# A change to a kernel

A Trainium2 kernel in raw Bass. Each change is traced through the code before it is run; then its result is given, and at the end why.

## The inputs

From the reference program:

~~~python
D_MODEL = 1024
BATCH = 1
SEQ = 128
DEPTH = 1
DEC_BATCH = 1
DEC_SEQ = 1024
PAST_LEN = 256
GRID_W = 64
HEAD_DIM = 64
N_HEADS = D_MODEL // HEAD_DIM
N_KV_HEADS = N_HEADS // 4
KV_GROUP = N_HEADS // N_KV_HEADS
ROPE_THETA = 10000.0
Q_BLOCK = 128
R_DK = 128
R_HEADS = D_MODEL // R_DK
R_DV = D_MODEL // R_HEADS
CHUNK = 64
D_FF = 2816
EPS = 1e-6
ATT_W = N_HEADS * HEAD_DIM
KV_W = N_KV_HEADS * HEAD_DIM
REC_K = R_HEADS * R_DK
REC_V = R_HEADS * R_DV
IN_WIDTHS = (ATT_W, KV_W, KV_W, REC_K, REC_K, REC_K, REC_V, REC_V, D_MODEL, D_MODEL)
IN_W = sum(IN_WIDTHS)
IN_SPLITS = tuple(int(s) for s in np.cumsum(IN_WIDTHS)[:-1])
kernel_name = "hybrid_gqa_hgrn2_diffusion_step"
_drawn_inputs = setup_inputs
def setup_inputs(seed: int = 0) -> dict:
    key = jax.random.key(seed)
    ks = jax.random.split(key, 24)
    d = D_MODEL
    def nrm(k, shape, s):
        return jax.random.normal(k, shape, jnp.float32) * s
    return {
        "x_prompt": nrm(ks[0], (BATCH, SEQ, d), 1.0),
        "x_sample": nrm(ks[1], (DEC_BATCH, DEC_SEQ, d), 1.0),
        "c": nrm(ks[2], (DEC_BATCH, d), 1.0),
        "cache_k": nrm(ks[3], (DEC_BATCH, DEPTH, PAST_LEN, N_KV_HEADS, HEAD_DIM), 1.0),
        "cache_v": nrm(ks[4], (DEC_BATCH, DEPTH, PAST_LEN, N_KV_HEADS, HEAD_DIM), 1.0),
        "state_hgrn": nrm(ks[5], (DEC_BATCH, DEPTH, 2, R_HEADS, R_DK, R_DV), 0.5),
        "c_ctx": nrm(ks[6], (d,), 1.0),
        "ada_w": nrm(ks[7], (DEPTH, d, 6 * d), 0.5 * d ** -0.5),
        "ada_b": nrm(ks[8], (DEPTH, 6 * d), 0.02),
        "norm1": 1.0 + nrm(ks[9], (DEPTH, d), 0.02),
        "norm2": 1.0 + nrm(ks[10], (DEPTH, d), 0.02),
        "w_in": nrm(ks[11], (DEPTH, d, IN_W), d ** -0.5),
        "q_norm": 1.0 + nrm(ks[12], (DEPTH, HEAD_DIM), 0.02),
        "k_norm": 1.0 + nrm(ks[13], (DEPTH, HEAD_DIM), 0.02),
        "hgrn_lb_logits": nrm(ks[14], (2, DEPTH + 1, REC_K), 0.1),
        "hgrn_norm": 1.0 + nrm(ks[15], (DEPTH, R_DV), 0.02),
        "w_o": nrm(ks[16], (DEPTH, d, d), d ** -0.5),
        "w_up": nrm(ks[17], (DEPTH, d, 2 * D_FF), d ** -0.5),
        "conv_w": nrm(ks[18], (DEPTH, 3, 2 * D_FF), 3 ** -0.5),
        "conv_b": nrm(ks[19], (DEPTH, 2 * D_FF), 0.02),
        "w_down": nrm(ks[20], (DEPTH, D_FF, d), D_FF ** -0.5),
        "final_norm": 1.0 + nrm(ks[21], (d,), 0.02),
    }
def setup_inputs(seed=0):
    import zlib
    import numpy as np
    out = dict(_drawn_inputs(seed))
    spreads = {}
    factors = {'cache_k': 8.0,
     'cache_v': 8.0,
     'state_hgrn': 8.0,
     'norm1': 2.889,
     'norm2': 8.0,
     'q_norm': 8.0,
     'k_norm': 7.841,
     'hgrn_norm': 8.0,
     'conv_b': 8.0,
     'final_norm': 7.484}
    for name, (base, spread) in spreads.items():
        noise = np.random.default_rng([zlib.crc32(name.encode()), seed]).standard_normal(out[name].shape)
        drawn = base * np.exp(spread * noise) if base else spread * noise
        out[name] = __import__('jax').numpy.asarray(drawn.astype(out[name].dtype))
    for name, factor in factors.items():
        out[name] = (out[name] * factor).astype(out[name].dtype)
    return out
~~~

## The kernel

This version passes the check below. Parts that the changes do not touch are left out, as marked.

~~~python
from contextlib import ExitStack
import concourse.bass as bass
from concourse import mybir
F32 = mybir.dt.float32
F32R = mybir.dt.float32r
BF16 = mybir.dt.bfloat16
ALU = mybir.AluOpType
ACT = mybir.ActivationFunctionType
LN_EXP = "natural_log_exp_and_others"
AX_X = mybir.AxisListType.X
P = 128
D = 1024
KC = D // P
T_CTX, T_LAT = 128, 1024
T = T_CTX + T_LAT
NT = T // P
G = 384
NG = T // G
# ... lines 19 to 22 left out
CH = 64
NCH = NT
RH = 8
D_FF = 2816
FB = D_FF // P
EPS = 1e-6
# ... lines 29 to 33 left out
        self.eng, self.sem, self.base, self.n = eng, sem, base, 0
# ... lines 35 to 46 left out
def build(nc, a, outs):
    y_prompt, y_sample, out_k, out_v, out_state = outs
# ... lines 49 to 52 left out
    gate_dram = nc.dram_tensor("gate_scratch", (2, D), F32, kind="Internal").ap()
# ... lines 54 to 58 left out
    with ExitStack() as ctx:
        def sb(name, shape, dt=F32, c=ctx):
            return c.enter_context(nc.sbuf_tensor(name, shape, dt))
# ... lines 62 to 64 left out
        def sem(name):
            sems.append(nc.alloc_semaphore(name))
            return sems[-1]
        HH = sb("act_hi", [P, KC, T], F32R)
        HL = sb("act_lo", [P, KC, T], F32R)
# ... lines 70 to 72 left out
        MOD = sb("mod", [P, 48, 2])
# ... lines 74 to 80 left out
        W = (sb("w_raw", [P, 2, KC, P]), sb("w_hi", [P, 3, KC, P], F32R), sb("w_lo", [P, 3, KC, P], F32R))
# ... lines 82 to 93 left out
def phase0(nc, a, sb_, pb_, sem, W, w_in, first_units, HH, HL, ident, ones, CW, MOD, A1, A2, lb, lb1, lb1n, rgain, C2, SEL):
    with ExitStack() as ctx:
        def sb(name, shape, dt=F32):
            return ctx.enter_context(nc.sbuf_tensor(name, shape, dt))
        WR, WH, WL = W
# ... lines 99 to 104 left out
        X = sb("x0", [P, NT, D])
# ... lines 106 to 113 left out
        SS = sb("ss0", [P, NT])
        RS = sb("rs0", [P, NT])
# ... lines 116 to 127 left out
        xt_done, hf_done, hf_done_a, hi_done, lo_done = sem("xt_done"), sem("hf_done"), sem("hf_done_act"), sem("hi_done"), sem("lo_done")
        v_ch = sem("v0_chain")
        GR = [(0, 1, 0), (1, 5, 1), (5, 9, 1)]
# ... lines 131 to 133 left out
        with nc.Block() as block:
# ... lines 135 to 165 left out
            def _(act):
# ... lines 167 to 184 left out
                def scaled_part(n):
# ... lines 186 to 190 left out
                    nc.scalar.activation(HF[:, n % 3, 0:(t1 - t0) * P], xps[:, n % 4, 0:(t1 - t0) * P], ACT.Identity,
                                         scale=A1[:, j, grp:grp + 1], bias=MOD[:, j, grp:grp + 1]).then_inc(hf_done_a, 1)
# ... lines 193 to 339 left out
def phase1(nc, a, sem, W, w_in64, HH, HL, ident, ones, lb, lb1, lb1n, rgain, w_in, rec_dram, out_state, spent, MOD, A2, C2, SEL):
    with ExitStack() as ctx:
        def sb(name, shape, dt=F32):
            return ctx.enter_context(nc.sbuf_tensor(name, shape, dt))
        def pb(name, shape):
            return ctx.enter_context(nc.psum_tensor(name, shape, F32))
        WR, WH, WL = W
        S = sb("states", [P, 2, NCH + 1, P])
# ... lines 348 to 355 left out
        BB = sb("cum_log_f", [P, T])
# ... lines 357 to 360 left out
        EPSB = sb("eps_r", [P, 1])
# ... lines 362 to 377 left out
        st = [sem("r_state_f"), sem("r_state_b")]
# ... lines 379 to 399 left out
        with nc.Block() as block:
# ... lines 401 to 628 left out
            def _(act):
# ... lines 630 to 649 left out
                def gate_logs(h):
                    nc.scalar.preload_act_table_set(LN_EXP)
                    act.wait_ge(proj_out, h * PG + (NG * U_RFB + NG + C_OUT))
                    for d in range(2):
                        nc.scalar.activation(GB[:, d], SIG[:, d, :], ACT.Ln, bias=lb[:, bass.ds(h + d * RH, 1)],
                                             scale=lb1[:, bass.ds(h + d * RH, 1)]).then_inc(log_f, 1)
# ... lines 656 to 728 left out
            def _(dve):
# ... lines 730 to 747 left out
                def gates(h, behind_mod=False):
                    ch = Chain(dve, dve_ch, h * 14)
                    chunks = lambda x: x.rearrange("p (c t) -> p c t", t=P)
                    for d in range(2):
# ... lines 752 to 755 left out
                        first = chunks(BB[:, :])[:, :, d * CH:(d + 1) * CH]
# ... lines 757 to 774 left out
                def chain_states(r):
                    dve.wait_ge(s0_in, r * 32 + 32)
                    dve.wait_ge(st_store, r * 32 + 1)
                    count = [0, 0]
# ... lines 779 to 834 left out
                def scale(g):
# ... lines 836 to 847 left out
def phase2(nc, a, sem, W, w_o, HH, HL, ident, w_in, w_in64, rec_dram, mix_dram, out_k, out_v, ps, spent):
    with ExitStack() as ctx:
        def sb(name, shape, dt=F32):
            return ctx.enter_context(nc.sbuf_tensor(name, shape, dt))
        WR, W_HI, W_LO = W
        WX_HI, WX_LO = sb("w2_hi", [P, KC, P], F32R), sb("w2_lo", [P, KC, P], F32R)
        WH = [W_HI[:, 0], W_HI[:, 1], W_HI[:, 2], WX_HI[:, :, :]]
        WL = [W_LO[:, 0], W_LO[:, 1], W_LO[:, 2], WX_LO[:, :, :]]
# ... lines 856 to 878 left out
        SS, RST, NV = sb("qk_ss", [P, 15]), sb("qk_rstd", [P, 15]), sb("qk_newton", [P, 15])
# ... lines 880 to 884 left out
        EPSB = sb("eps_a", [P, 1])
        B_S, B_F, B_X, B_ST, B_PV, B_PROJ = 0, 1, 2, 3, 6, 6
# ... lines 887 to 969 left out
        with nc.Block() as block:
# ... lines 971 to 1057 left out
            def _(pool):
# ... lines 1059 to 1184 left out
                for s in range(NSTEP):
                    kv, n = step_of(s)
                    more = kv + 1 < NKV
                    late = n == 8 and more
# ... lines 1189 to 1225 left out
            def _(pe):
                X, F = ps[:, B_X, :], ps[:, B_F, :]
# ... lines 1228 to 1620 left out
            def _(dve):
# ... lines 1622 to 1700 left out
                def gate(kv):
                    dve.wait_ge(att_ok, NS * (kv + 1))
                    dve.wait_ge(za_sig, kv + 1)
                    for j in range(2):
                        nc.vector.tensor_tensor(ATT[:, j, :], ATT[:, j, :], ZA[:, j, :], ALU.mult).then_inc(za_mul, 1)
# ... lines 1706 to 1822 left out
                nc.vector.tensor_scalar(RN[:, :], RN[:, :], -1.0, 2.0, ALU.mult, ALU.add).then_inc(r_ref, 1)
# ... lines 1824 to 1828 left out
                last_low(3)
def phase3(nc, a, sem, W, HH, HL, MOD, CW, A2, w_o, w_up, w_down, ident, ones, y_prompt, y_sample, ps, x1_dram, g_dram, gate_dram):
    with ExitStack() as ctx:
# ... lines 1832 to 1838 stand in the diff
            BIG = sb("w3_units", [P, 10, KC, P], F32R, early)
            LN = sb("norm_ws", [P, 4, G], F32, early)
            Y = sb("xy", [P, 3, D], F32, early)
            XO = sb("resid_out", [P, 3, 512], F32, early)
        with ExitStack() as mid:
            XL = sb("sums_lo", [P, KC, T], F32R, mid)
# ... lines 1845 to 1870 stand in the diff
        OUT = [(0, 2 * Q - 1), (2 * Q - 1, T)]
        SLOT_H = [WH[:, 2, K1], WH[:, 2, K2], WX[:, 0], WH[:, 0, K1], WH[:, 0, K2], WH[:, 1, K1], WH[:, 1, K2]]
        SLOT_L = [WL[:, 2, K1], WL[:, 2, K2], WX[:, 1], WL[:, 0, K1], WL[:, 0, K2], WL[:, 1, K1], WL[:, 1, K2]]
# ... lines 1874 to 1879 left out
        xt_done, xt_out = sem("o_xt_done"), sem("o_xt_out")
        o_done, res_ok = sem("o_proj_done"), sem("o_res_ok")
        l_sq, acc_ok, ss_done, ss_sqrt, rs_ok = sem("o_sq_ok"), sem("o_acc_ok"), sem("o_ss_done"), sem("o_ss_sqrt"), sem("o_rs_ok")
        pre_ok, hi_ok, lo_ok = sem("o_pre_ok"), sem("o_hi_ok"), sem("o_lo_ok")
# ... lines 1884 to 1887 left out
        up_done, up_out = sem("f_up_done"), sem("f_up_out")
# ... lines 1889 to 1893 left out
        prod, act_ev, dve_ev = sem("f_product"), sem("f_act_taken"), sem("f_dve_taken")
        cen, taps, silu_ok, g_ok = sem("f_centre"), sem("f_taps"), sem("f_silu_ok"), sem("f_g_ok")
        g_st = [sem(f"f_g_store{p}") for p in range(2)]
        wd_in = [sem(f"d_w_in{i}") for i in range(2)]
        wd_hi, wd_ok = sem("d_w_hi"), sem("d_w_ok")
# ... lines 1899 to 1905 stand in the diff
        F = FB - 1
        ND = NG * FB
        SETS = [(7, 0), (2, 3), (4, 6), (1, 5)]
        OH = [WH[:, 0], WH[:, 1], WH[:, 2]] + [BIG[:, i] for i in range(5)]
        OL = [WL[:, 0], WL[:, 1], WL[:, 2]] + [BIG[:, 5 + i] for i in range(5)]
# ... lines 1911 to 1913 left out
        TURNS = [("x", t) for t in range(6)] + [("o", t) for t in range(3)] + [("x", t) for t in range(6, 9)] + [("o", t) for t in range(3, 9)]
        TURN_AT = {u: 2 * i for i, u in enumerate(TURNS)}
        def x_rows(t):
            return a["x_prompt"][0] if t == 0 else a["x_sample"][0, (t - 1) * P:t * P, :]
        with nc.Block() as block:
            @block.sync
            def _(sp):
# ... lines 1921 to 1969 left out
                def load_wd(d):
                    if d >= 2:
                        sp.wait_ge(wd_ok, d - 1)
                    sp.dma_start(WDR[d % 2], w_down[d % FB]).then_inc(wd_in[d % 2], 16)
                def load_g(d):
                    g, f = divmod(d, FB)
                    if d >= 3:
                        sp.wait_ge(gd_ok, d - 2)
                    if d == F:
                        for p in range(2):
                            sp.wait_ge(g_st[p], 16 * FB + 1)
                    sp.dma_start(GR[:, d % 3, :], g_dram[f][:, g * G:(g + 1) * G]).then_inc(g_in[d % 3], 16)
                def load_x1(t):
# ... lines 1983 to 1991 stand in the diff
                load_wd(0)
                load_wd(1)
                store_g(FB - 2, 1, 2 * (FB - 2) + C_G + 2)
                store_g(FB - 1, 0, 2 * (FB - 2) + C_G + 3)
                for p in range(2):
                    sp.wait_ge(g_st[p], 16 * F + 1)
# ... lines 1998 to 2029 stand in the diff
                    if j >= 5:
                        pool.wait_ge(o_raw[j % 3], 16)
                    nc.gpsimd.tensor_copy(OH[j], WR[j % 3]).then_inc(o_hi, 1)
                    pool.wait_ge(o_hi, j - 2)
                    nc.gpsimd.tensor_tensor(OL[j], WR[j % 3], OH[j].bitcast(F32), ALU.subtract).then_inc(o_split, 1)
                def split_first(s):
                    pool.wait_ge(raw_in[s], 16)
                    pool.wait_ge(o_done, 2 * KC + s + 1)
                    nc.gpsimd.tensor_copy(WH[:, s], W_RAW[:, s]).then_inc(w_first_hi, 1)
                    pool.wait_ge(w_first_hi, s + 1)
                    nc.gpsimd.tensor_tensor(WL[:, s], W_RAW[:, s], WH[:, s].bitcast(F32), ALU.subtract).then_inc(w_first, 1)
# ... lines 2041 to 2056 left out
                def low(i, done):
                    pool.wait_ge(w_hi, done)
                    nc.gpsimd.tensor_tensor(SLOT_L[i], SRC[i], SLOT_H[i].bitcast(F32), ALU.subtract).then_inc(w_ok[i], 1)
                def weights(f, sums, his, ahead):
                    for s in range(2):
                        pool.wait_ge(raw_in[s], ahead)
                    nc.gpsimd.tensor_tensor(ST[:, 0], W_RAW[:, 1, K1], W_RAW[:, 1, K2], ALU.add).then_inc(w_sum, 1)
                    nc.gpsimd.tensor_tensor(ST[:, 2], W_RAW[:, 0, K1], W_RAW[:, 1, K1], ALU.subtract).then_inc(w_sum, 1)
                    pool.wait_ge(w_sum, sums + 1)
                    nc.gpsimd.tensor_tensor(ST[:, 1], ST[:, 0], W_RAW[:, 0, K1], ALU.subtract).then_inc(w_sum, 1)
                    low(0, his + 1)
                    low(1, his + 2)
                    pool.wait_ge(w_ok[1], f)
# ... lines 2070 to 2082 stand in the diff
                    n = KC * g + j
                    if n < 2:
                        pe.sem_inc(o_done, 1)
# ... lines 2086 to 2090 left out
                    for k in range(KC):
                        m = three_pass(nc, ps[:, B_OUT + n % 4, 0:G], OH[j][:, k], OL[j][:, k],
                                       HH[:, k, g * G:(g + 1) * G], HL[:, k, g * G:(g + 1) * G], k, k == KC - 1)
# ... lines 2094 to 2151 left out
                def product(p, i, bank, adds):
                    hi, lo = sums(p, i)
                    out = ps[:, bank, 0:Q]
# ... lines 2155 to 2158 left out
                    m.then_inc(prod, 1)
                def piece(f, p, g, first=False):
                    def weight(i):
# ... lines 2162 to 2172 stand in the diff
                    pe.wait_ge(dve_ev, 5 * g + 3)
                    product(p, 2, 3, False)
                    weight(3)
                    pe.wait_ge(dve_ev, 5 * g + 1)
                    if first:
# ... lines 2178 to 2180 left out
                    pe.wait_ge(act_ev, 2 * g + (C_A + 1))
                    product(p, 4, p, True)
                    weight(5)
                    pe.wait_ge(dve_ev, 5 * g + 5)
                    product(p, 5, 6, False)
                    weight(6)
# ... lines 2187 to 2223 stand in the diff
                def x_out(t):
                    for q in range(2):
                        n = TURN_AT["x", t] + q
                        act.wait_ge(xt_done, n + 1)
                        nc.scalar.activation(X1[:, 4 * q:4 * q + 4, t * P:(t + 1) * P], ps[:, B_XT + n % 3, :].rearrange("p (j c) -> p j c", j=4), ACT.Copy).then_inc(xt_out, 1)
                def rows_out(t):
                    for q in range(2):
                        n, m = TURN_AT["o", t] + q, 2 * t + q
                        act.wait_ge(xt_done, n + 1)
# ... lines 2233 to 2249 left out
                def normed_hi(g, j):
                    act.wait_ge(pre_ok, KC * g + j + 1)
                    for t0, t1, grp in split_groups(g):
                        nc.scalar.activation(HH[:, j, t0:t1], X1[:, j, t0:t1], ACT.Identity, bias=MOD[:, 24 + j, grp:grp + 1])
                        m = nc.scalar.activation(X1[:, j, t0:t1], X1[:, j, t0:t1], ACT.Identity, bias=MOD[:, 24 + j, grp:grp + 1])
                    m.then_inc(hi_ok, 1)
# ... lines 2256 to 2273 left out
                def up_first(n):
                    s, g = FIRST[n]
                    act.wait_ge(up_done, n + 1)
                    nc.scalar.activation(U[:, s, g * G:(g + 1) * G], ps[:, n % UP_BANKS, 0:G], ACT.Copy).then_inc(up_out, 1)
                def sum_high(p, i):
                    act.wait_ge(sum_ok[p], (3, 2, 4)[i])
                    rows, cols = ((K2, N2[p]), (K1, N2[p]), (K2, N1[p]))[i]
                    nc.scalar.activation(BXH[:, i, :, p * Q:(p + 1) * Q], X1[:, rows, cols], ACT.Copy).then_inc(sum_hi[p], 1)
                def last_sum_high(p):
                    act.wait_ge(up_done, 4 + 2 * p)
                    act.wait_ge(sum_ok[p], 4)
# ... lines 2285 to 2290 stand in the diff
                def silu(q_p, done):
                    act.wait_ge(taps, done)
                    c0, c1 = OUT[q_p]
                    nc.scalar.activation(C[:, 0, c0:c1], C[:, 0, c0:c1], ACT.Silu).then_inc(silu_ok, 1)
                def high(i, sums, landed):
# ... lines 2296 to 2299 left out
                    nc.scalar.activation(SLOT_H[i], SRC[i], ACT.Copy).then_inc(w_hi, 1)
                for t in range(6, NT):
                    rows_out(t)
# ... lines 2303 to 2338 stand in the diff
                    act.wait_ge(dve_ev, 5 * g + C_D)
                    act.wait_ge(act_ev, 2 * g + C_A)
                    centre(1 - p, before, 0, g + C_G)
                    centre(1 - p, before, 1, g + C_G)
                    act.wait_ge(prod, 7 * g + (C_P + 1))
                    nc.scalar.activation(TMP[:, p, :], ps[:, p, 0:Q], ACT.Copy).then_inc(act_ev, 1)
                    def next_high(i):
                        if more and p == 1:
# ... lines 2347 to 2353 stand in the diff
                    act.wait_ge(prod, 7 * g + (C_P + 5))
                    act.wait_ge(g_ok, g + (C_G + 1))
                    nc.scalar.activation(U[:, 0, N1[p]], ps[:, p, 0:Q], ACT.Copy).then_inc(act_ev, 1)
                    for i in range(4, 7):
                        next_high(i)
                with act.Fori(0, FB - 2) as r:
                    taken(r, 0, True)
                    taken(r, 1, True)
# ... lines 2362 to 2385 stand in the diff
                gated_high(1)
                act.wait_ge(dve_ev, C_D + 10 * F)
# ... lines 2388 to 2402 stand in the diff
                dve.sem_inc(dve_ev, C_D)
                dve.sem_inc(g_ok, C_G)
                for p in range(2):
                    dve.sem_inc(g_st[p], 1)
                def residual(g, j):
                    n = KC * g + j
                    if j == 0:
                        dve.wait_ge(xt_out, TURN_AT["x", 3 * g + 2] + 2)
# ... lines 2411 to 2431 left out
                def token_sums(p):
                    h11, h12, h21, h22 = X1[:, K1, N1[p]], X1[:, K1, N2[p]], X1[:, K2, N1[p]], X1[:, K2, N2[p]]
                    dve.wait_ge(lo_ok, 16 + 8 * p)
                    nc.vector.tensor_tensor(h11, h12, h11, ALU.subtract).then_inc(sum_ok[p], 1)
                    nc.vector.tensor_tensor(h12, h22, h12, ALU.subtract).then_inc(sum_ok[p], 1)
                    dve.wait_ge(sum_ok[p], 1)
                    nc.vector.tensor_tensor(h22, h22, h11, ALU.subtract).then_inc(sum_ok[p], 1)
                    dve.wait_ge(sum_ok[p], 3)
                    nc.vector.tensor_tensor(h21, h21, h22, ALU.subtract).then_inc(sum_ok[p], 1)
                def sums_low(p):
                    for n, i in enumerate((1, 0, 2)):
# ... lines 2443 to 2446 left out
                        nc.vector.tensor_tensor(XL[:, rows, cols], X1[:, rows, cols], BXH[:, i, :, p * Q:(p + 1) * Q].bitcast(F32), ALU.subtract).then_inc(sum_lo[p], 1)
                def last_sum_low(p):
                    dve.wait_ge(sum_hi[p], 4)
                    dve.wait_ge(up_done, 4 + 2 * p)
                    nc.vector.tensor_tensor(HL[:, K1, N2[p]], X1[:, K1, N1[p]], HH[:, K1, N2[p]].bitcast(F32), ALU.subtract).then_inc(sum_lo[p], 1)
                def tap(p, f, s, k):
                    c0, c1 = OUT[p]
                    for r0, r1 in RANGES:
                        t0, t1 = max(c0, r0 + (k == 0)), min(c1, r1 - (k == 2))
                        if t0 < t1:
# ... lines 2457 to 2476 stand in the diff
                    dve.wait_ge(g_st[p], stored)
                    c0, c1 = OUT[p]
                    nc.vector.tensor_tensor(GF[:, c0:c1], C[:, 0, c0:c1], C[:, 1, c0:c1], ALU.mult).then_inc(g_ok, 1)
# ... lines 2480 to 2485 left out
                            for i in {3: (0,), 4: (1, 2), 5: (3, 4), 6: (5, 6), 7: (7, 8)}[j]:
                                normed(g - 1, i)
                token_sums(0)
# ... lines 2489 to 2564 stand in the diff
def shape_constants():
    import numpy as np
    s, t = np.arange(P)[:, None], np.arange(P)[None, :]
    half = t[:, 0:CH]
    mask = np.concatenate([np.where(t < CH, s >= t, s <= t), np.where(s < CH, s <= half, s - CH >= half)], axis=1).astype(np.float32)
    half, grid_w = HEAD // 2, 64
    inv = (1.0 / (10000.0 ** (np.arange(0, half, 2, dtype=np.float32) / np.float32(half)))).astype(np.float32)
# ... lines 2572 to 2576 left out
def kernel(**inputs):
# ... lines 2578 to 2587 left out
    outs = [nc.dram_tensor(f"out_{i}", s, F32, kind="ExternalOutput").ap() for i, s in enumerate(_OUTS)]
# ... lines 2589 to 2591 left out
~~~

## The check

Each version is built for the chip and then run in the instruction-level simulator with its race detector on. The run must end, and the outputs must be finite and agree with the reference within bounds. A version can fail by a data race, a semaphore race, a deadlock, NaN or inf, wrong values, a read of memory that it has not written, or a refusal by the build. The simulator fills memory that was never written with NaN and refuses most reads of bytes that still belong to an earlier tile.

## Change 1, to the kernel above

~~~diff
--- before.py
+++ after.py
@@ -1832,7 +1832,7 @@
         def sb(name, shape, dt=F32, c=ctx):
             return c.enter_context(nc.sbuf_tensor(name, shape, dt))
         W_RAW, WH, WL = W
-        SS, RS, EPSB = sb("ss5", [P, NT]), sb("rs5", [P, NT]), sb("eps5", [P, 1])
+        SS, RS, EPSB = sb("ss5", [P, NT + 1]), sb("rs5", [P, NT]), sb("eps5", [P, 1])
         Q = T // 4
         with ExitStack() as early:
             X1 = sb("resid_t", [P, KC, T], F32, early)
@@ -1845,26 +1845,24 @@
             BXH = sb("sums_hi", [P, 3, 4, 2 * Q], F32R, mid)
             U = sb("up", [P, 2, T], F32, mid)
             WX = sb("w3_seventh", [P, 2, 4, P], F32R, mid)
+            TMP = sb("products", [P, 4, Q], F32, mid)
+            GF = sb("gated", [P, T], F32, mid)
             ST = sb("w3_sums", [P, 3, 4, P], F32, mid)
             C = sb("conv", [P, 2, T], F32, mid)
-            GF = sb("gated", [P, T], F32, mid)
-            TMP = sb("products", [P, 4, Q], F32, mid)
         with ExitStack() as late:
             Y2 = sb("y_rows", [P, 3, D], F32, late)
             FN = sb("final_gain", [P, D], F32, late)
             G2B = sb("gate_rows", [P, 2, D], F32, late)
-            ZB = sb("gated_down", [P, D], F32, late)
-            JK = sb("junk5", [P, D], F32, late)
-            sb("pad5", [P, 4 * Q * 8 - 8 * D], F32, late)
-            sb("pad6", [P, 3 * 4 * 2 * Q + 2 * T + 8 * P], F32, late)
+            ZB = sb("gated_down", [P, 3, D], F32, late)
+            sb("pad6", [P, 3 * 4 * 2 * Q + 2 * T + 8 * P + 4 * Q + T], F32, late)
             GR = sb("gated_raw", [P, 3, G], F32, late)
         SQ, ACC, RSB = LN[:, 0:2, :], LN[:, 2, :], LN[:, 3, :]
         WX_RAW = XO[:, 0:2, :].rearrange("p a (k c) -> p (a k) c", c=P)
         WR = [W_RAW[:, 0], W_RAW[:, 1], WX_RAW]
-        GHL = BXH[:, 0].rearrange("p k t -> p (k t)").rearrange("p (r a t) -> p r a t", r=3, a=2)
+        GHL = BXH[:, 0:2].rearrange("p i k t -> p (i k t)").rearrange("p (r a t) -> p r a t", a=2, t=G)
         WDR = [W_RAW[:, i].rearrange("p k c -> p (k c)") for i in range(2)]
-        WDH = [WH[:, i].rearrange("p k c -> p (k c)") for i in (2, 0, 1)]
-        WDL = [WL[:, i].rearrange("p k c -> p (k c)") for i in (2, 0, 1)]
+        WDH = [WH[:, i].rearrange("p k c -> p (k c)") for i in (2, 0, 1)] + [HH[:, 0, 0:D]]
+        WDL = [WL[:, i].rearrange("p k c -> p (k c)") for i in (2, 0, 1)] + [HL[:, 0, 0:D]]
         K1, K2 = slice(0, 4), slice(4, 8)
         N1 = [slice(2 * Q * p, 2 * Q * p + Q) for p in range(2)]
         N2 = [slice(2 * Q * p + Q, 2 * Q * p + 2 * Q) for p in range(2)]
@@ -1899,7 +1897,7 @@
         g_in = [sem(f"d_g_in{i}") for i in range(3)]
         gd_hi, gd_ok, d_done, tile_done, z_out = sem("d_g_hi"), sem("d_g_ok"), sem("d_done"), sem("d_tile_done"), sem("d_z_out")
         fn_in, x1_in = sem("y_gain_in"), [sem(f"y_x1_in{i}") for i in range(3)]
-        z_mul, z_add, sq, root, rs, yo = sem("y_mul"), sem("y_add"), sem("y_sq"), sem("y_root"), sem("y_rs"), sem("y_out")
+        z_seven, z_add, sq, sq_last, root, rs, yo = sem("y_add_seven"), sem("y_add"), sem("y_sq"), sem("y_sq_last"), sem("y_root"), sem("y_rs"), sem("y_out")
         st = [sem(f"y_store{i}") for i in range(3)]
         eps_ok = sem("y_eps_ok")
         C_A, C_D, C_P, C_G = 3, 6, 1, 2
@@ -1983,9 +1981,9 @@
                     if t >= 3:
                         sp.wait_ge(st[t % 3], 16 * (t // 3))
                     sp.dma_start(Y2[:, t % 3, :], x1_dram[t]).then_inc(x1_in[t % 3], 16)
-                def store_y(t):
-                    sp.wait_ge(yo, t + 1)
-                    sp.dma_start(y_prompt[0] if t == 0 else y_sample[0, (t - 1) * P:t * P, :], Y2[:, t % 3, :]).then_inc(st[t % 3], 16)
+                def store_y(t, made, cols=slice(0, D)):
+                    sp.wait_ge(yo, made)
+                    sp.dma_start(y_prompt[0][:, cols] if t == 0 else y_sample[0, (t - 1) * P:t * P, cols], Y2[:, t % 3, cols]).then_inc(st[t % 3], 16)
                 store_g(FB - 3, 1, 2 * (FB - 3) + C_G + 2)
                 store_g(FB - 2, 0, 2 * (FB - 3) + C_G + 3)
                 sp.wait_ge(w_ok[5], F)
@@ -1998,32 +1996,34 @@
                 sp.wait_ge(w_ok[6], F)
                 for d in range(3):
                     load_g(d)
+                for d in range(2, 4):
+                    load_wd(d)
+                    load_g(d + 1)
                 store_g(FB - 1, 1, 2 * (FB - 1) + C_G + 2)
                 sp.wait_ge(prod, C_P + 14 * F)
                 sp.wait_ge(gate_st, 32)
                 for i in range(3):
                     sp.wait_ge(x1_st[i], 96)
-                for d in range(2, ND):
+                for d in range(4, ND):
                     load_wd(d)
-                    if d >= 3:
+                    if d >= 5:
                         load_g(d)
                     if d == 6:
                         sp.dma_start(FN[:, :], a["final_norm"].partition_broadcast(P)).then_inc(fn_in, 16)
-                        for g in range(2):
-                            sp.dma_start(G2B[:, g, :], gate_dram[g].partition_broadcast(P)).then_inc(fn_in, 16)
-                        for t in range(3):
-                            load_x1(t)
-                    for g in range(1, NG):
-                        if d == FB * g + 8:
-                            for i in range(3):
-                                store_y(3 * (g - 1) + i)
-                        if d == FB * g + 12:
-                            for i in range(3):
-                                load_x1(3 * g + i)
-                for t in range(NT - 3, NT):
-                    store_y(t)
+                    if 7 <= d < 9:
+                        sp.dma_start(G2B[:, d - 7, :], gate_dram[d - 7].partition_broadcast(P)).then_inc(fn_in, 16)
+                    g, f = divmod(d, FB)
+                    if g and f == 9:
+                        for i in range(3):
+                            store_y(3 * (g - 1) + i, 3 * (g - 1) + i + 1)
+                    if 12 <= f < 15:
+                        load_x1(3 * g + f - 12)
+                store_y(6, 7)
+                store_y(8, 8, slice(0, 512))
+                store_y(8, 9, slice(512, D))
+                store_y(7, 10)
                 for i in range(3):
-                    sp.wait_ge(st[i], 16 * (NT // 3))
+                    sp.wait_ge(st[i], 64 if i == 2 else 48)
             @block.gpsimd
             def _(pool):
                 def split_unit(j):
@@ -2070,13 +2070,16 @@
                     nc.gpsimd.tensor_tensor(ST[:, 1], W_RAW[:, 0, K2], ST[:, 1], ALU.subtract).then_inc(w_sum, 1)
                     for i in range(2, 7):
                         low(i, his + i + 1)
-                pool.wait_ge(pre_ok, KC * NG)
+                pool.wait_ge(xt_done, TURN_AT["x", NT - 1] + 2)
                 weights(1, 0, 0, 32)
                 with pool.Fori(0, FB - 2) as r:
                     weights(r + 2, r * 4 + 4, r * 7 + 7, r * 16 + 48)
                 for d in range(ND):
                     pool.wait_ge(wd_hi, d + 1)
-                    nc.gpsimd.tensor_tensor(WDL[d % 3], WDR[d % 2], WDH[d % 3].bitcast(F32), ALU.subtract).then_inc(wd_ok, 1)
+                    nc.gpsimd.tensor_tensor(WDL[d % 4], WDR[d % 2], WDH[d % 4].bitcast(F32), ALU.subtract).then_inc(wd_ok, 1)
+                pool.wait_ge(z_out, 16)
+                pool.wait_ge(x1_in[1], 48)
+                nc.gpsimd.tensor_tensor(Y2[:, 1, :], Y2[:, 1, :], ZB[:, 1, :], ALU.add).then_inc(z_seven, 1)
             @block.tensor
             def _(pe):
                 def out_group(g, j):
@@ -2162,11 +2165,15 @@
                         if p == 0:
                             pe.wait_ge(w_ok[i], f)
                     weight(0)
+                    if first and p == 0:
+                        pe.wait_ge(up_out, 4)
+                        pe.wait_ge(xt_out, 2 * len(TURNS))
                     pe.wait_ge(act_ev, 2 * g + 1)
                     product(p, 0, p, False)
                     weight(1)
                     pe.wait_ge(dve_ev, 5 * g + 2)
                     if first:
+                        pe.wait_ge(up_out, 6)
                         pe.wait_ge(sum_lo[p], 2)
                     product(p, 1, 2, False)
                     weight(2)
@@ -2187,37 +2194,49 @@
                     pe.wait_ge(dve_ev, 5 * g + (C_D + 3))
                     product(p, 6, 4 + p, True)
                 pe.sem_inc(prod, C_P)
-                pe.wait_ge(up_out, 6)
-                pe.wait_ge(xt_out, 2 * len(TURNS))
                 for p in range(2):
                     piece(1, p, p, True)
                 with pe.Fori(1, FB - 1) as r:
                     for p in range(2):
                         piece(r + 1, p, r * 2 + p)
-                for d in range(ND):
-                    g, f = divmod(d, FB)
+                def down_data(d):
                     pe.wait_ge(wd_ok, d + 1)
                     pe.wait_ge(gd_ok, d + 1)
+                def down_bank_free(n):
+                    if n < 3:
+                        pe.wait_ge(act_ev, C_A + 4 * F)
+                        pe.wait_ge(dve_ev, C_D + 10 * F - 5 + (0, 2, 4)[n])
+                    elif n == 3:
+                        pe.wait_ge(dve_ev, C_D + 10 * F)
+                    else:
+                        pe.wait_ge(z_out, 2 * (n - 4) + 2)
+                def down(d, i, half):
+                    g, f = divmod(d, FB)
+                    out = ps[:, SETS[(3 * g + i) % 4][half], :]
+                    cols = slice(half * 512, half * 512 + 512)
+                    gh, gl = (GHL[:, d % 4, b, i * P:(i + 1) * P] for b in range(2))
+                    nc.tensor.matmul(out, gh, WDH[d % 4][:, cols], start=(f == 0), stop=False)
+                    nc.tensor.matmul(out, gl, WDH[d % 4][:, cols], start=False, stop=False)
+                    return nc.tensor.matmul(out, gh, WDL[d % 4][:, cols], start=False, stop=(f == F))
+                for d in range(ND - 3):
+                    g, f = divmod(d, FB)
+                    down_data(d)
                     for i in range(3):
-                        n = 3 * g + i
                         if f == 0:
-                            if g == 0:
-                                pe.wait_ge(act_ev, C_A + 4 * F)
-                                pe.wait_ge(dve_ev, C_D + 10 * F - 5 + (0, 2, 4)[i])
-                            elif n == 3:
-                                pe.wait_ge(dve_ev, C_D + 10 * F)
-                            else:
-                                pe.wait_ge(z_out, 2 * (n - 4) + 2)
+                            down_bank_free(3 * g + i)
                         for half in range(2):
-                            out = ps[:, SETS[n % 4][half], :]
-                            cols = slice(half * 512, half * 512 + 512)
-                            gh, gl = (GHL[:, d % 3, b, i * P:(i + 1) * P] for b in range(2))
-                            nc.tensor.matmul(out, gh, WDH[d % 3][:, cols], start=(f == 0), stop=False)
-                            nc.tensor.matmul(out, gl, WDH[d % 3][:, cols], start=False, stop=False)
-                            m = nc.tensor.matmul(out, gh, WDL[d % 3][:, cols], start=False, stop=(f == F))
+                            m = down(d, i, half)
                         if f == F and i < 2:
                             m.then_inc(tile_done, 1)
                     m.then_inc(d_done, 1)
+                for i in range(3):
+                    for half in range(2):
+                        for d in range(ND - 3, ND):
+                            if i == 0 and half == 0:
+                                down_data(d)
+                            m = down(d, i, half)
+                        if half or i == 2:
+                            m.then_inc(tile_done, 1)
             @block.scalar
             def _(act):
                 act.sem_inc(act_ev, C_A)
@@ -2285,6 +2304,7 @@
                     nc.scalar.activation(HH[:, K1, N2[p]], X1[:, K1, N1[p]], ACT.Copy).then_inc(sum_hi[p], 1)
                 def centre(q_p, f, s, free):
                     c0, c1 = OUT[q_p]
+                    act.wait_ge(up_out, 6 if q_p else 4)
                     act.wait_ge(g_ok, free)
                     nc.scalar.activation(C[:, s, c0:c1], U[:, s, c0:c1], ACT.Identity, scale=CW[:, 1, bass.ds(f + s * FB, 1)],
                                          bias=CW[:, 3, bass.ds(f + s * FB, 1)]).then_inc(cen, 1)
@@ -2303,36 +2323,35 @@
                 root_mean(2)
                 act.wait_ge(o_done, KC * NG)
                 up_first(0)
+                for j in range(4):
+                    normed_hi(2, j)
+                up_first(1)
+                for j in range(4, KC):
+                    normed_hi(2, j)
+                up_first(2)
                 sum_high(0, 1)
                 sum_high(0, 0)
-                sum_high(0, 2)
-                for j in range(KC):
-                    normed_hi(2, j)
-                    if j == 3:
-                        up_first(1)
-                up_first(2)
                 high(0, 0, 32)
                 high(1, 0, 32)
                 high(2, 0, 32)
                 up_first(3)
+                sum_high(0, 2)
                 last_sum_high(0)
                 for i in range(3):
                     act.wait_ge(x1_st[i], 96)
-                act.wait_ge(up_out, 4)
                 centre(0, 0, 0, C_G)
                 centre(0, 0, 1, C_G)
                 up_first(4)
                 high(3, 0, 32)
                 high(4, 0, 32)
-                sum_high(1, 1)
-                sum_high(1, 0)
-                sum_high(1, 2)
-                silu(0, 4)
                 up_first(5)
                 high(5, 0, 32)
                 high(6, 0, 32)
+                sum_high(1, 1)
+                sum_high(1, 0)
+                silu(0, 4)
+                sum_high(1, 2)
                 last_sum_high(1)
-                act.wait_ge(up_out, 6)
                 def taken(r, p, more):
                     g = r * 2 + p
                     before = r if p == 0 else r + 1
@@ -2347,7 +2366,7 @@
                             act.wait_ge(prod, 7 * g + (C_P + i + 1))
                             high(i, r * 4 + 4, r * 16 + 48)
                     next_high(0)
-                    silu(1 - p, r * 12 + (11 if p == 0 else 16))
+                    silu(1 - p, r * 12 + (10 if p == 0 else 16))
                     next_high(1)
                     next_high(2)
                     next_high(3)
@@ -2362,24 +2381,31 @@
                 taken(FB - 2, 0, False)
                 taken(FB - 2, 1, False)
                 def down_high(d):
-                    if d < 3:
-                        act.wait_ge(prod, C_P + 14 * F - 7 + (3, 5, 7)[d])
+                    if d < 4:
+                        act.wait_ge(prod, C_P + 14 * F - 7 + (3, 5, 7, 7)[d])
                     else:
-                        act.wait_ge(d_done, d - 2)
+                        act.wait_ge(d_done, d - 3)
                     act.wait_ge(wd_in[d % 2], 16 * (d // 2 + 1))
-                    nc.scalar.activation(WDH[d % 3], WDR[d % 2], ACT.Copy).then_inc(wd_hi, 1)
+                    nc.scalar.activation(WDH[d % 4], WDR[d % 2], ACT.Copy).then_inc(wd_hi, 1)
                 def gated_high(d):
-                    if d < 3:
-                        act.wait_ge(prod, C_P + 14 * F - 7 + 2)
+                    if d < 4:
+                        act.wait_ge(prod, C_P + 14 * F - 7 + (2, 2, 2, 3)[d])
                     else:
-                        act.wait_ge(d_done, d - 2)
+                        act.wait_ge(d_done, d - 3)
                     act.wait_ge(g_in[d % 3], 16 * (d // 3 + 1))
-                    nc.scalar.activation(GHL[:, d % 3, 0, :], GR[:, d % 3, :], ACT.Copy).then_inc(gd_hi, 1)
+                    nc.scalar.activation(GHL[:, d % 4, 0, :], GR[:, d % 3, :], ACT.Copy).then_inc(gd_hi, 1)
                 def mean_root(t):
-                    act.wait_ge(z_add, 2 * t + 2)
-                    nc.scalar.activation(JK[:, :], Y2[:, t % 3, :], ACT.Square, accum_out=SS[:, t:t + 1]).then_inc(sq, 1)
+                    if t == 7:
+                        act.wait_ge(z_seven, 1)
+                    else:
+                        act.wait_ge(z_add, 2 * t + 2)
+                    nc.scalar.activation(ZB[:, t % 3, :], Y2[:, t % 3, :], ACT.Square, accum_out=SS[:, t:t + 1]).then_inc(sq, 1)
                     act.wait_ge(sq, t + 1)
                     nc.scalar.activation(RS[:, t:t + 1], SS[:, t:t + 1], ACT.Sqrt, scale=1.0 / D, bias=EPSB[:, 0:1]).then_inc(root, 1)
+                def last_square(half):
+                    cols = slice(half * 512, half * 512 + 512)
+                    act.wait_ge(z_add, 15 + half)
+                    nc.scalar.activation(ZB[:, 2, cols], Y2[:, 2, cols], ACT.Square, accum_out=SS[:, 8 + half:9 + half]).then_inc(sq_last, 1)
                 down_high(0)
                 down_high(1)
                 gated_high(0)
@@ -2388,15 +2414,21 @@
                 act.wait_ge(act_ev, C_A + 4 * F)
                 centre(1, F, 0, 2 * F + C_G)
                 centre(1, F, 1, 2 * F + C_G)
-                silu(1, 12 * F + 11)
-                for d in range(2, ND):
+                down_high(2)
+                gated_high(2)
+                silu(1, 12 * F + 10)
+                for d in range(3, ND):
                     down_high(d)
                     gated_high(d)
                     g, f = divmod(d, FB)
                     if g and 4 <= f < 7:
                         mean_root(3 * (g - 1) + f - 4)
-                for t in range(NT - 3, NT):
-                    mean_root(t)
+                mean_root(6)
+                last_square(0)
+                mean_root(7)
+                last_square(1)
+                act.wait_ge(sq_last, 3)
+                nc.scalar.activation(RS[:, 8:9], SS[:, 9:10], ACT.Sqrt, scale=1.0 / D, bias=SS[:, 8:9]).then_inc(root, 1)
             @block.vector
             def _(dve):
                 nc.vector.memset(EPSB[:, :], EPS).then_inc(eps_ok, 1)
@@ -2457,20 +2489,16 @@
                             c = C[:, s, t0:t1]
                             nc.vector.scalar_tensor_tensor(c, U[:, s, t0 + k - 1:t1 + k - 1], CW[:, k, bass.ds(f + s * FB, 1)],
                                                            c, ALU.mult, ALU.add).then_inc(taps, 1)
+                def first_tap(p, f, s, centres):
+                    dve.wait_ge(cen, centres + s + 1)
+                    tap(p, f, s, 0)
+                def last_tap(p, f, s, count):
+                    dve.wait_ge(taps, count + (2 - p) * (2 * s + 1))
+                    tap(p, f, s, 2)
                 def conv(p, f, count, centres):
-                    if p == 0:
-                        for s in range(2):
-                            dve.wait_ge(cen, centres + s + 1)
-                            tap(0, f, s, 0)
-                            dve.wait_ge(taps, count + 4 * s + 2)
-                            tap(0, f, s, 2)
-                    else:
-                        for s in range(2):
-                            dve.wait_ge(cen, centres + s + 1)
-                            tap(1, f, s, 0)
-                        for s in range(2):
-                            dve.wait_ge(taps, count + s + 1)
-                            tap(1, f, s, 2)
+                    for s in range(2):
+                        first_tap(p, f, s, centres)
+                        last_tap(p, f, s, count)
                 def gate(p, count, silus, stored):
                     dve.wait_ge(taps, count)
                     dve.wait_ge(silu_ok, silus)
@@ -2489,76 +2517,121 @@
                 inverse_root(2)
                 for j in range(KC + 1):
                     normed(2, j)
+                token_sums(1)
                 sums_low(0)
-                token_sums(1)
                 last_sum_low(0)
                 conv(0, 0, 0, 0)
+                gate(0, 8, 1, 1)
                 sums_low(1)
-                gate(0, 8, 1, 1)
                 last_sum_low(1)
-                def taken(r, p):
+                def taken(r, p, conv_first):
                     g = r * 2 + p
+                    q = 1 - p
                     before = r if p == 0 else r + 1
                     base = r * 12 + 8 if p == 0 else r * 12 + 12
-                    conv(1 - p, before, base, g * 2 + 2)
+                    if conv_first:
+                        first_tap(q, before, 0, g * 2 + 2)
+                        last_tap(q, before, 0, base)
                     dve.wait_ge(prod, 7 * g + (C_P + 2))
                     dve.wait_ge(act_ev, 2 * g + (C_A + 1))
                     nc.vector.tensor_tensor(TMP[:, 2, :], ps[:, 2, 0:Q], TMP[:, p, :], ALU.add).then_inc(dve_ev, 1)
-                    gate(1 - p, r * 12 + (12 if p == 0 else 20), g + 2, before * 16 + 1)
+                    if conv_first:
+                        first_tap(q, before, 1, g * 2 + 2)
                     dve.wait_ge(prod, 7 * g + (C_P + 3))
                     dve.wait_ge(dve_ev, 5 * g + (C_D + 1))
                     nc.vector.tensor_tensor(TMP[:, 3, :], ps[:, 3, 0:Q], TMP[:, 2, :], ALU.add).then_inc(dve_ev, 1)
+                    if conv_first:
+                        last_tap(q, before, 1, base)
                     dve.wait_ge(prod, 7 * g + (C_P + 4))
                     dve.wait_ge(dve_ev, 5 * g + (C_D + 2))
                     nc.vector.tensor_tensor(U[:, 1, N2[p]], ps[:, 4 + p, 0:Q], TMP[:, 3, :], ALU.add).then_inc(dve_ev, 1)
+                    if not conv_first:
+                        conv(q, before, base, g * 2 + 2)
+                    gate(q, r * 12 + (12 if p == 0 else 20), g + 2, before * 16 + 1)
                     dve.wait_ge(prod, 7 * g + (C_P + 6))
                     nc.vector.tensor_tensor(U[:, 1, N1[p]], ps[:, 6, 0:Q], TMP[:, 3, :], ALU.add).then_inc(dve_ev, 1)
                     dve.wait_ge(prod, 7 * g + (C_P + 7))
                     nc.vector.tensor_tensor(U[:, 0, N2[p]], ps[:, 4 + p, 0:Q], TMP[:, 2, :], ALU.add).then_inc(dve_ev, 1)
-                with dve.Fori(0, FB - 1) as r:
-                    taken(r, 0)
-                    taken(r, 1)
+                taken(0, 0, True)
+                taken(0, 1, True)
+                with dve.Fori(1, FB - 1) as r:
+                    taken(r, 0, True)
+                    taken(r, 1, True)
                 def gated_low(d):
                     dve.wait_ge(gd_hi, d + 1)
-                    nc.vector.tensor_tensor(GHL[:, d % 3, 1, :], GR[:, d % 3, :], GHL[:, d % 3, 0, :].bitcast(F32), ALU.subtract).then_inc(gd_ok, 1)
-                def residual_rows(t):
+                    nc.vector.tensor_tensor(GHL[:, d % 4, 1, :], GR[:, d % 3, :], GHL[:, d % 4, 0, :].bitcast(F32), ALU.subtract).then_inc(gd_ok, 1)
+                def z_rows(t, half):
                     g, i = divmod(t, 3)
-                    if i < 2:
-                        dve.wait_ge(tile_done, 2 * g + i + 1)
-                    else:
-                        dve.wait_ge(d_done, FB * (g + 1))
-                    if t == 0:
-                        dve.wait_ge(fn_in, 48)
-                    if t:
-                        dve.wait_ge(z_add, 2 * t)
-                    dve.wait_ge(x1_in[i], 16 * (g + 1))
-                    for half in range(2):
-                        cols = slice(half * 512, half * 512 + 512)
-                        nc.vector.tensor_tensor(ZB[:, cols], ps[:, SETS[t % 4][half], :], G2B[:, 1 if t else 0, cols], ALU.mult).then_inc(z_out, 1)
-                    for half in range(2):
-                        cols = slice(half * 512, half * 512 + 512)
-                        dve.wait_ge(z_out, 2 * t + half + 1)
-                        nc.vector.tensor_tensor(Y2[:, i, cols], Y2[:, i, cols], ZB[:, cols], ALU.add).then_inc(z_add, 1)
-                def normed_rows(t):
+                    if half == 0:
+                        if t == 8:
+                            dve.wait_ge(tile_done, 7)
+                        elif i == 2:
+                            dve.wait_ge(d_done, FB * (g + 1))
+                        else:
+                            dve.wait_ge(tile_done, 2 * g + i + 1)
+                        if t == 0:
+                            dve.wait_ge(fn_in, 48)
+                        if t >= 3:
+                            dve.wait_ge(sq, t - 2)
+                    elif t == 8:
+                        dve.wait_ge(tile_done, 8)
+                    cols = slice(half * 512, half * 512 + 512)
+                    nc.vector.tensor_tensor(ZB[:, i, cols], ps[:, SETS[t % 4][half], :], G2B[:, 1 if t else 0, cols], ALU.mult).then_inc(z_out, 1)
+                def add_rows(t, half):
+                    i = t % 3
+                    cols = slice(half * 512, half * 512 + 512)
+                    dve.wait_ge(z_out, 2 * t + half + 1)
+                    dve.wait_ge(x1_in[i], 16 * (t // 3 + 1))
+                    nc.vector.tensor_tensor(Y2[:, i, cols], Y2[:, i, cols], ZB[:, i, cols], ALU.add).then_inc(z_add, 1)
+                def normed_rows(t, made, halves=(slice(0, D),)):
                     dve.wait_ge(root, t + 1)
                     nc.vector.reciprocal(RS[:, t:t + 1], RS[:, t:t + 1]).then_inc(rs, 1)
-                    dve.wait_ge(rs, t + 1)
-                    nc.vector.scalar_tensor_tensor(Y2[:, t % 3, :], Y2[:, t % 3, :], RS[:, t:t + 1], FN[:, :], ALU.mult, ALU.mult).then_inc(yo, 1)
+                    dve.wait_ge(rs, made)
+                    for cols in halves:
+                        nc.vector.scalar_tensor_tensor(Y2[:, t % 3, cols], Y2[:, t % 3, cols], RS[:, t:t + 1], FN[:, cols], ALU.mult, ALU.mult).then_inc(yo, 1)
                 gated_low(0)
                 gated_low(1)
                 conv(1, F, 12 * F + 8, 4 * F + 2)
+                gated_low(2)
                 gate(1, 12 * F + 12, 2 * F + 2, 16 * F + 1)
-                for d in range(2, ND):
+                for d in range(3, ND):
                     g, f = divmod(d, FB)
                     gated_low(d)
-                    if g and 1 <= f < 4:
-                        residual_rows(3 * (g - 1) + f - 1)
+                    t0 = 3 * (g - 1)
+                    if g and f == 1:
+                        for t in (t0, t0 + 1):
+                            z_rows(t, 0)
+                            z_rows(t, 1)
+                        add_rows(t0, 0)
+                        add_rows(t0, 1)
+                    if g and f == 2:
+                        z_rows(t0 + 2, 0)
+                        z_rows(t0 + 2, 1)
+                        add_rows(t0 + 1, 0)
+                        add_rows(t0 + 1, 1)
+                    if g and f == 3:
+                        add_rows(t0 + 2, 0)
+                        add_rows(t0 + 2, 1)
                     if g and 5 <= f < 8:
-                        normed_rows(3 * (g - 1) + f - 5)
-                for t in range(NT - 3, NT):
-                    residual_rows(t)
-                for t in range(NT - 3, NT):
-                    normed_rows(t)
+                        normed_rows(t0 + f - 5, t0 + f - 4)
+                z_rows(6, 0)
+                z_rows(6, 1)
+                add_rows(6, 0)
+                add_rows(6, 1)
+                z_rows(7, 0)
+                z_rows(7, 1)
+                normed_rows(6, 7)
+                z_rows(8, 0)
+                dve.wait_ge(z_out, 17)
+                dve.wait_ge(x1_in[2], 48)
+                nc.vector.tensor_tensor(Y2[:, 2, 0:512], Y2[:, 2, 0:512], ZB[:, 2, 0:512], ALU.add).then_inc(z_add, 1)
+                z_rows(8, 1)
+                dve.wait_ge(z_out, 18)
+                nc.vector.tensor_tensor(Y2[:, 2, 512:D], Y2[:, 2, 512:D], ZB[:, 2, 512:D], ALU.add).then_inc(z_add, 1)
+                dve.wait_ge(sq_last, 1)
+                nc.vector.tensor_scalar(SS[:, 8:9], SS[:, 8:9], 1.0 / D, EPS, ALU.mult, ALU.add).then_inc(sq_last, 1)
+                normed_rows(8, 8, (slice(0, 512), slice(512, D)))
+                normed_rows(7, 9)
 _INS = ["x_prompt", "x_sample", "c", "cache_k", "cache_v", "state_hgrn", "c_ctx", "ada_w", "ada_b", "norm1", "norm2",
         "w_in", "q_norm", "k_norm", "hgrn_lb_logits", "hgrn_norm", "w_o", "w_up", "conv_w", "conv_b", "w_down", "final_norm"]
 _OUTS = [(1, T_CTX, D), (1, T_LAT, D), (1, 1, T_CTX, NKV, HEAD), (1, 1, T_CTX, NKV, HEAD), (1, 1, 2, RH, P, P)]
~~~

### Trace

1. Hunks in order.
 - SS gains a tenth column.
 - The mid layout moves TMP, GF, ST and C.
 - In late, ZB gets 3 slots, JK and pad5 go, and pad6 grows.
 - GHL gets 4 used slots; WDH and WDL get a fourth slot in HH and HL.
 - Semaphores: z_mul becomes z_seven; sq_last is new.
 - SP: column stores, earlier loads, final counts.
 - Pool: its first wait changes, slots go mod 4, and it adds tile 7's rows.
 - PE: up_out and xt_out waits move into `piece`; the last three d run tile by tile.
 - ACT: reordered start, wait in `centre`, silu count 10, mod 4, split last square.
 - DVE: conv split, `taken` reordered, new row tail.

2. Mid layout, in bytes from X1's start. X1/XL cover 0..36864 and BIG 36864..77824, filled by BXH, U and WX. LN is 77824..83968, Y ..96256, XO ..102400. Now TMP is 77824..82432 (LN 0..2), GF ..87040 (LN 3 plus Y), ST ..93184 (inside Y), C ..102400 (end of Y plus XO). The end is unchanged.

3. Does ST overwrite live Y? Pool now waits `xt_done` at TURN_AT["x",8]+2 = 22+2 = 24. The "x" turns are indices 0..5 and 9..11, so 24 covers all x transposes; PE matmuls complete in order. ST no longer touches LN, so dropping the pre_ok wait loses nothing there.

4. C over XO: ACT waits `x1_st[i]` 96 on all three before the first `centre`, so XO's stores have landed. TMP over LN: ACT's first TMP write follows `normed_hi(2, 7)`, which waits pre_ok 24. GF over RSB is DVE after its own normed, whose last wait, `hi_ok` 24, follows ACT's wait for pre_ok 24; its Y part follows residual's xt_out 24.

5. Late layout. Y2 ..12288, FN ..16384, G2B ..24576, ZB ..36864: exactly XL. pad6 is 27648+9216+4096+4608+4608 = 50176, so GR starts at 87040, ST's start. GR loads still follow `w_ok[5]` and `w_ok[6]` at F, and Y2/FN/G2B loads follow `prod` at C_P+14F.

6. PE start. Product 0 goes to bank 0 with up_out only 4. Could up 4 still sit in bank 0? UP_BANKS is left out. With 3 banks, up 3 uses bank 0 and up 5 bank 2, matching waits 4 and 6 exactly; with 4 banks up 4 would collide. The printed lines do not decide it. xt_out 36 still precedes all products, and piece p=1 (bank 1) follows up_out 6.

7. ACT/DVE start: is there a cycle? ACT runs normed_hi(2) before sum_high(0); DVE runs token_sums(0) and normed(2), then token_sums(1) (lo_ok 24), then sums_low(0). ACT's sum_high(0,2) follows up_first(3), which PE feeds without needing any product. DVE's gate(0) needs silu(0,4), which ACT reaches after sum_high(1,1) and (1,0), whose sum_ok[1] came earlier. sum_high(1,2) then serves sums_low(1). No cycle in the printed lines.

8. Tap counts. For p=0 each tap splits at 128 into two instructions, 8 per conv; for p=1 one each, 4. `last_tap` waits count+2 and +6 for p=0, +1 and +3 for p=1; these are the counts after each first_tap. Silu on C[:,0]: p=1 finishes s=0 at 8+2=10, p=0 at 12+4=16. Both constants agree.

9. U overwrites in `taken(r,0)`: U[:,1,288:576] is written after first_tap(1,·,1) read index 574, and `cen` covers ACT's read of 575. In p=1, conv(0) reads up to 575 while N1[1] starts at 576. PE's first four products need only earlier dve_ev, so moving gate after the third U step blocks nobody. The unrolled r=0 plus Fori(1,21) still covers r=0..20.

10. Down slots. d=3 writes HH[:,0,0:1024] after prod C_P+14F, all products. GHL slot 3 lies in BXH[:,1]; its table entry is 3, but ACT runs down_high(3) first, which waits for all seven. d=4 waits d_done 1; d=65 waits 62, and PE reaches 63 in its main loop.

11. SP early loads: load_wd(2) needs wd_ok 1, load_g(3) gd_ok 1, load_g(4) gd_ok 2, all from DVE/Pool work before the last gate. DVE's gated_low(2) needs gated_high(2), issued before silu(1). So store_g(21,1) is reachable.

12. Tail on PE: main loop gives tile_done 4; the tail gives 5 (tile 6), 6 (tile 7), 7 and 8 (tile 8's halves). z_rows waits 5, 6, 7, 8. Tile 8 uses banks 7 and 0, so DVE reads bank 7 while PE fills bank 0. n=7 and n=8 wait z_out 8 and 10, supplied by DVE at d=45, whose data needs only d_done 42.

13. Row tail. z_out is 14 after tile 6, 16 after 7, 17 and 18 for 8; Pool waits 16. z_add is 14, then 15 and 16, matching last_square. ZB reuse: z_rows(t) waits sq t-2, after mean_root(t-3). mean_root(7) gives sq 8 and root 8; the last Sqrt gives root 9. rs and yo: 7; 8 with yo 8 and 9; then 9 with yo 10. Store waits agree; st[2] totals 64.

14. sq_last has two incrementing engines. Can the wait for 1 be met wrongly? DVE increments only after that wait, and the Trainium skill's PSUM page describes ACT's queue as strict FIFO, so last_square(0) is first. Value 3 needs all three. SS[:,8:9] becomes sum/D+EPS and serves as a legal [P,1] bias; the result is the full mean root.

15. Loads: FN at d=6, G2B at 7 and 8 give 48. load_x1 at f=12..14 follows stores at f=9, whose yo comes from DVE at f=5..7, with gated data already loaded. No stall.

16. No fault follows from the printed lines. The riskiest access is product 0 into bank 0, with `pe.wait_ge(up_out, 4)` closing it if the ups rotate over three banks. Next is C over XO, closed by the x1_st waits. The forecast is a pass.

Verdict before the run: it passes the check (chance of passing: 82 in 100).

### Result

The version passed the check. It also gave the right result on a Trainium2 chip.

## Why change 1 passed

A near version failed with a data race:

~~~text
RaceCondition: Single-core race (core 0)
READ(products) without proper synchronization with prior op WRITE(gated_raw) that updates d_g_in2 to 16, but this READ only waited on d_g_in2 >= 0 since its last clear or decrement (400 increments before that are not counted). The prior op is SDMA packets on HWDGE queue of SP (qSPDynamicHW) engines 0,1,2,3,4,5,6,7,8,9,10,11,12,13,14,15 (#310 on engine 0).
Prior Instruction I-14528 :  SP DMACopy out=[dt.float32@gated_raw_set+768:[[1152, 128], [1, 384]]] in=[dt.float32@gated_scratch_set+294912:[[1152, 128], [1, 384]]] queue=qSPDynamicHW mode=Copy oob_is_err=True cce_op=AluOpType.bypass single_packet=False ant_dge_precooked=True  update:S[d_g_in2]+=16
[cut]
~~~

From that version to this one:

~~~diff
--- before.py
+++ after.py
@@ -1855,5 +1855,5 @@
             G2B = sb("gate_rows", [P, 2, D], F32, late)
             ZB = sb("gated_down", [P, 3, D], F32, late)
-            sb("pad6", [P, 3 * 4 * 2 * Q + 2 * T + 8 * P], F32, late)
+            sb("pad6", [P, 3 * 4 * 2 * Q + 2 * T + 8 * P + 4 * Q + T], F32, late)
             GR = sb("gated_raw", [P, 3, G], F32, late)
         SQ, ACC, RSB = LN[:, 0:2, :], LN[:, 2, :], LN[:, 3, :]
~~~

The change moves `TMP`, `GF`, `ST` and `C`, and `GR`'s place is set by the late buffers declared before it, of which `pad6` is the last. Counted from the start of `X1`, `TMP` is 77824..82432 and `ST` is 87040..93184. The late buffers before `pad6` end at 36864. The new pad is 50176 bytes, so `GR` is 87040..91648, inside `ST`.

That place is safe because SP issues `load_g(0)` to `load_g(2)` after `sp.wait_ge(w_ok[5], F)` and `sp.wait_ge(w_ok[6], F)`. By then Pool has finished the last trip of `low`, and with it the use of the weight sums. Those loads come before `sp.wait_ge(prod, C_P + 14 * F)`, so nothing in them waits for the last products.

The near version's pad lacked `4 * Q + T`, which is 9216 bytes. Its `GR` was 77824..82432, exactly `TMP`. The message's write starts at element 768 of `gated_raw`, from element 294912 = 2 × 147456 of the scratch: that is `load_g(2)` into slot 2. Elements 768 to 1151 lie in `TMP` slots 2 and 3, so the cut reader is likely one of DVE's reads of those slots in the last `taken`. It waited on `d_g_in2` only for 0. The deciding rule comes from the code and the message: a DMA may overwrite an aliased buffer that another engine's compute reads in the same Block only after a wait that covers its last reader.

The trace in hindsight. Steps 2 and 5 decided it: they placed `GR` at 87040, `ST`'s start, and named the `w_ok` waits. Step 16 ranked another access, product 0 into bank 0, as riskiest; the near run shows `GR`'s place was the tighter point.

One wording is false. Step 9: "after the third U step"; that line is DVE's third `dve_ev` increment of the trip and its first `U` write.

Step 6 rested on the left-out `UP_BANKS`; the pass shows no collision in the simulator but does not print the value. Step 7 leaned on left-out PE lines and step 8 on the left-out `RANGES`; the run's end and right values agree with both. The chip run gave the right result too.

To carry over. When buffers in one aliased region are reordered, recompute in bytes every pad that places a later buffer, and check that the waits before its first load cover the last reader of the buffer it now overlays.
